# Sample tile's low parts packed beside its high parts for a two-pass 128-column matmul, with SBUF buffers re-placed to make room

A Trainium2 kernel in raw Bass, reviewed for correctness before it was run.

## The reference

~~~python
import jax, jax.numpy as jnp
from jax import lax
import numpy as np
D_MODEL = 1024
BATCH = 1
SEQ = 1024
DEPTH = 1
DEC_BATCH = 1
DEC_SEQ = 64
PAST_LEN = 256
CHUNK = 64
N_META = 16
D_CONV = D_MODEL // 2
CONV_WIDTH = 3
RET_HEADS = 4
RET_HEAD_DIM = 128
D_RET = RET_HEADS * RET_HEAD_DIM
D_MIX = D_CONV + D_RET
D_FF = 4 * D_MODEL
ROPE_BASE = 10000.0
NORM_EPS = 1e-6
GN_EPS = 1e-5
D_IN = 3 * D_CONV + 4 * D_RET
IN_SPLITS = (D_CONV, 2 * D_CONV, 3 * D_CONV, 3 * D_CONV + D_RET, 3 * D_CONV + 2 * D_RET, 3 * D_CONV + 3 * D_RET)
kernel_name = "hymba_shortconv_retnet_stream_step"
def rmsnorm(x, w):
    xf = x.astype(jnp.float32)
    y = xf * lax.rsqrt(jnp.mean(xf * xf, axis=-1, keepdims=True) + NORM_EPS)
    return (y * w.astype(jnp.float32)).astype(x.dtype)
def rotary(x, pos):
    half = RET_HEAD_DIM // 2
    inv_freq = ROPE_BASE ** (-jnp.arange(half, dtype=jnp.float32) / half)
    ang = pos[:, None] * inv_freq[None, :]
    cos = jnp.cos(ang)[None, :, None, :]
    sin = jnp.sin(ang)[None, :, None, :]
    x1, x2 = x[..., :half], x[..., half:]
    return jnp.concatenate([x1 * cos - x2 * sin, x1 * sin + x2 * cos], axis=-1)
def retention_log_gamma():
    return jnp.log(1.0 - 2.0 ** (-5.0 - jnp.arange(RET_HEADS, dtype=jnp.float32)))
def retention_block(q, k, v, s, log_gamma):
    L = q.shape[1]
    idx = jnp.arange(L, dtype=jnp.float32)
    diff = idx[:, None] - idx[None, :]
    decay = jnp.where(diff[None] >= 0,
                      jnp.exp(jnp.maximum(diff, 0.0)[None] * log_gamma[:, None, None]), 0.0)
    scores = jnp.einsum("bihd,bjhd->bhij", q, k) * decay[None]
    inner = jnp.einsum("bhij,bjhe->bihe", scores, v)
    cross_decay = jnp.exp((idx + 1.0)[:, None] * log_gamma[None, :])
    cross = jnp.einsum("bihd,bhde->bihe", q, s) * cross_decay[None, :, :, None]
    k_decay = jnp.exp((L - 1.0 - idx)[:, None] * log_gamma[None, :])
    s_new = jnp.exp(L * log_gamma)[None, :, None, None] * s + jnp.einsum(
        "bjhd,bjhe,jh->bhde", k, v, k_decay)
    return inner + cross, s_new
def retention_seq(q, k, v, s, lead):
    log_gamma = retention_log_gamma()
    outs = []
    if lead > 0:
        o, s = retention_block(q[:, :lead], k[:, :lead], v[:, :lead], s, log_gamma)
        outs.append(o)
        q, k, v = q[:, lead:], k[:, lead:], v[:, lead:]
    bsz, T = q.shape[0], q.shape[1]
    if T <= CHUNK:
        o, s = retention_block(q, k, v, s, log_gamma)
        outs.append(o)
    else:
        nc = T // CHUNK
        def to_chunks(a):
            return a.reshape(bsz, nc, CHUNK, RET_HEADS, RET_HEAD_DIM).transpose(1, 0, 2, 3, 4)
        def step(state, qkv):
            qc, kc, vc = qkv
            oc, state = retention_block(qc, kc, vc, state, log_gamma)
            return state, oc
        s, o = lax.scan(step, s, (to_chunks(q), to_chunks(k), to_chunks(v)))
        outs.append(o.transpose(1, 0, 2, 3, 4).reshape(bsz, T, RET_HEADS, RET_HEAD_DIM))
    o = jnp.concatenate(outs, axis=1) if len(outs) > 1 else outs[0]
    return o, s
def hybrid_layer(h, pos, conv_hist, ret_state, lead,
                 norm_mix_w, w_in, conv_w, ret_gn_w, w_out, norm_ffn_w, w_up, w_down):
    bsz, T, _ = h.shape
    hn = rmsnorm(h, norm_mix_w)
    proj = hn @ w_in
    xt, b_gate, c_gate, q, k, v, g = jnp.split(proj, IN_SPLITS, axis=-1)
    ucat = jnp.concatenate([conv_hist.astype(h.dtype), c_gate * xt], axis=1)
    conv_y = conv_w[0] * ucat[:, :T] + conv_w[1] * ucat[:, 1:T + 1] + conv_w[2] * ucat[:, 2:]
    conv_out = b_gate * conv_y
    new_hist = ucat[:, T:]
    def heads(a):
        return a.astype(jnp.float32).reshape(bsz, T, RET_HEADS, RET_HEAD_DIM)
    qh = rotary(heads(q), pos)
    kh = rotary(heads(k), pos) * (RET_HEAD_DIM ** -0.5)
    vh = heads(v)
    o, new_state = retention_seq(qh, kh, vh, ret_state.astype(jnp.float32), lead)
    mu = jnp.mean(o, axis=-1, keepdims=True)
    var = jnp.mean(jnp.square(o - mu), axis=-1, keepdims=True)
    o = ((o - mu) * lax.rsqrt(var + GN_EPS)).reshape(bsz, T, D_RET) * ret_gn_w.astype(jnp.float32)
    ret_out = (jax.nn.silu(g.astype(jnp.float32)) * o).astype(h.dtype)
    h = h + jnp.concatenate([conv_out, ret_out], axis=-1) @ w_out
    f = jnp.square(jax.nn.relu(rmsnorm(h, norm_ffn_w) @ w_up)) @ w_down
    return h + f, new_hist, new_state.astype(h.dtype)
def setup_inputs(seed: int = 0) -> dict:
    key = jax.random.key(seed)
    ks = jax.random.split(key, 14)
    f32 = jnp.float32
    return {
        "x_prompt": jax.random.normal(ks[0], (BATCH, SEQ, D_MODEL), f32),
        "x_sample": jax.random.normal(ks[1], (DEC_BATCH, DEC_SEQ, D_MODEL), f32),
        "state_conv": jax.random.normal(ks[2], (DEPTH, DEC_BATCH, CONV_WIDTH - 1, D_CONV), f32),
        "state_ret": 0.5 * jax.random.normal(ks[3], (DEPTH, DEC_BATCH, RET_HEADS, RET_HEAD_DIM, RET_HEAD_DIM), f32),
        "meta_tokens": jax.random.normal(ks[4], (N_META, D_MODEL), f32),
        "norm_mix_w": 1.0 + 0.02 * jax.random.normal(ks[5], (DEPTH, D_MODEL), f32),
        "w_in": jax.random.normal(ks[6], (DEPTH, D_MODEL, D_IN), f32) * D_MODEL ** -0.5,
        "conv_w": jax.random.normal(ks[7], (DEPTH, CONV_WIDTH, D_CONV), f32) * CONV_WIDTH ** -0.5,
        "ret_gn_w": 1.0 + 0.02 * jax.random.normal(ks[8], (DEPTH, D_RET), f32),
        "w_out": jax.random.normal(ks[9], (DEPTH, D_MIX, D_MODEL), f32) * D_MIX ** -0.5,
        "norm_ffn_w": 1.0 + 0.02 * jax.random.normal(ks[10], (DEPTH, D_MODEL), f32),
        "w_up": jax.random.normal(ks[11], (DEPTH, D_MODEL, D_FF), f32) * D_MODEL ** -0.5,
        "w_down": jax.random.normal(ks[12], (DEPTH, D_FF, D_MODEL), f32) * D_FF ** -0.5,
        "norm_final_w": 1.0 + 0.02 * jax.random.normal(ks[13], (D_MODEL,), f32),
    }
def reference(x_prompt, x_sample, state_conv, state_ret, meta_tokens, norm_mix_w, w_in, conv_w,
              ret_gn_w, w_out, norm_ffn_w, w_up, w_down, norm_final_w):
    bp = x_prompt.shape[0]
    meta = jnp.broadcast_to(meta_tokens[None].astype(x_prompt.dtype), (bp, N_META, D_MODEL))
    hp = jnp.concatenate([meta, x_prompt], axis=1)
    pos_p = jnp.arange(hp.shape[1], dtype=jnp.float32) - float(N_META)
    hs = x_sample
    pos_s = jnp.arange(x_sample.shape[1], dtype=jnp.float32) + float(PAST_LEN)
    zero_hist = jnp.zeros((bp, CONV_WIDTH - 1, D_CONV), x_prompt.dtype)
    zero_ret = jnp.zeros((bp, RET_HEADS, RET_HEAD_DIM, RET_HEAD_DIM), jnp.float32)
    conv_p, ret_p, conv_s, ret_s = [], [], [], []
    for l in range(DEPTH):
        params = (norm_mix_w[l], w_in[l], conv_w[l], ret_gn_w[l], w_out[l], norm_ffn_w[l], w_up[l], w_down[l])
        hp, cp, rp = hybrid_layer(hp, pos_p, zero_hist, zero_ret, N_META, *params)
        hs, cs, rs = hybrid_layer(hs, pos_s, state_conv[l], state_ret[l], 0, *params)
        conv_p.append(cp)
        ret_p.append(rp)
        conv_s.append(cs)
        ret_s.append(rs)
    y_prompt = rmsnorm(hp[:, N_META:], norm_final_w)
    y_sample = rmsnorm(hs, norm_final_w)
    return (y_prompt, y_sample, jnp.stack(conv_p), jnp.stack(ret_p), jnp.stack(conv_s), jnp.stack(ret_s))
_drawn_inputs = setup_inputs
def setup_inputs(seed=0):
    import zlib
    import numpy as np
    out = dict(_drawn_inputs(seed))
    spreads = {}
    factors = {'ret_gn_w': 21.857, 'norm_ffn_w': 10.561, 'norm_final_w': 20.413, 'state_conv': 5.04}
    for name, (base, spread) in spreads.items():
        noise = np.random.default_rng([zlib.crc32(name.encode()), seed]).standard_normal(out[name].shape)
        drawn = base * np.exp(spread * noise) if base else spread * noise
        out[name] = __import__('jax').numpy.asarray(drawn.astype(out[name].dtype))
    for name, factor in factors.items():
        out[name] = (out[name] * factor).astype(out[name].dtype)
    return out
~~~

## The kernel before

This version passed the check below.

Parts that the change does not touch are left out, as marked.

~~~python
from contextlib import ExitStack
import numpy as np
import concourse.bass as bass
from concourse import mybir
F32 = mybir.dt.float32
F32R = mybir.dt.float32r
ALU = mybir.AluOpType
ACT = mybir.ActivationFunctionType
P = 128
D = 1024
SEQ = 1024
SAMPLE = 64
PAST = 256
META = 16
DC = 512
HEADS = 4
HD = 128
FF = 4 * D
DIN = 3 * DC + 4 * HEADS * HD
EPS = 1e-6
GN_EPS = 1e-5
KT = D // P
TX = META + SEQ + SAMPLE
TY = SEQ + SAMPLE
TILES = (TY + P - 1) // P
XTILES = (TX + P - 1) // P
BLK = 368
CGX = [(0, 368), (368, 368), (736, 368)]
CGQ = [(16, 352), (368, 368), (736, 368)]
CGY = [(0, 368), (368, 368), (736, 352)]
CONV = [(0, SEQ, META - 2), (SEQ, SAMPLE, META + SEQ)]
UNITS = [("v", 3 * DC + 2 * DC, CGX), ("k", 3 * DC + DC, CGX), ("q", 3 * DC, CGQ),
         ("g", 3 * DC + 3 * DC, CGQ), ("xt", 0, CGX), ("c", 2 * DC, CGX), ("b", DC, CGQ)]
NU = len(UNITS)
HALVES = 2 * NU
STEPS = ["vA", "vB", "vC", "kC", "UC", "kA", "UA", "sC", "sA", "oC", "oA", "kB", "UB", "tC", "tA",
         "sB", "oB", "tB"]
FIRST = {"vA": (2, 0), "vB": (2, 1), "vC": (2, 2), "kC": (2, 3), "UC": (2, 4), "kA": (2, 5), "UA": (3, 0)}
AFTER = {(1, 1): "vA", (1, 2): "vB", (1, 3): "vC", (2, 2): "kC", (2, 3): "UC", (2, 4): "kA",
         (2, 5): "UA", (3, 2): "sC", (3, 3): "sA", (3, 4): "oC", (3, 5): "oA", (4, 0): "kB",
         (4, 1): "UB", (4, 2): "tC", (4, 3): "tA", (4, 4): "sB", (5, 1): "oB", (5, 5): "tB"}
NS = len(STEPS)
AFTER_FIRST = {**{at: s for at, s in AFTER.items() if s not in FIRST}, **{at: s for s, at in FIRST.items()}}
BY_ACT = ["vA", "vB", "vC", "kC", "kA", "kB"]
BY_DVE = [s for s in STEPS if s not in BY_ACT]
ACT_UNITS = ["v", "g", "xt"]
DVE_UNITS = ["k", "q", "c", "b"]
MIX_PARTS = ["tC", "tA", "tB", 0, 1, 2]
KORDER = [4, 5, 6, 7, 0, 1, 2, 3]
GROUPS = 8
FT = FF // GROUPS // P
# ... lines 52 to 73 left out
def build(nc, x_prompt, x_sample, state_conv, state_ret, meta_tokens, norm_mix_w, w_in, conv_w, ret_gn_w,
# ... lines 75 to 77 left out
    with ctx:
        base = (nc.sbuf_base + 31) // 32 * 32
        place = {"at": base}
        def region(size):
            at = place["at"]
            place["at"] = at + (size + 31) // 32 * 32
            return at
        def sb(name, shape, at, dt=F32):
            return nc.alloc_sbuf_tensor_at(name, shape, dt, offset=at)
        r1 = region(2 * KT * TX * 4)
        hn_hi = sb("hn_hi", [P, KT, TX], r1, F32R)
        hn_lo = sb("hn_lo", [P, KT, TX], r1 + KT * TX * 4, F32R)
        wo_hi = sb("wo_hi", [P, KT, D], r1, F32R)
        wo_lo = sb("wo_lo", [P, KT, D], r1 + KT * TX * 4, F32R)
        f_hi = sb("f_hi", [P, FT, TY], r1, F32R)
        f_lo = sb("f_lo", [P, FT, TY], r1 + FT * TY * 4, F32R)
        wd_hi = sb("wd_hi", [P, FT, D], r1 + 2 * FT * TY * 4, F32R)
        wd_lo = sb("wd_lo", [P, FT, D], r1 + 2 * FT * TY * 4 + FT * D * 4, F32R)
        r2 = region(2 * KT * TY * 4)
        xr = sb("xr", [P, 4, D], r2)
        mid_hi = sb("mid_hi", [P, KT, TY], r2, F32R)
        mid_lo = sb("mid_lo", [P, KT, TY], r2 + KT * TY * 4, F32R)
        ws_hi = sb("ws_hi", [P, 2, 4, P], region(4096), F32R)
        ws_lo = sb("ws_lo", [P, 2, 4, P], region(4096), F32R)
        raw = sb("raw", [P, 4, 512], region(8192))
        normw = sb("normw", [P, D], region(4096))
        ident = sb("ident", [P, P], region(512))
        bn = sb("bn", [P, 4, 6], region(96))
        mv = sb("mv", [P, 2], region(8))
        gs = sb("gs", [P, 3, 4], region(48))
        small = sb("small", [P, 4, 4], region(64))
        inv_ms = sb("inv_ms", [P, TILES], region(36))
        eps = sb("eps", [P, 1], region(4))
        r3 = place["at"]
        v_tok = sb("v_tok", [P, 10, HD], region(10 * HD * 4))
        u = sb("u", [P, TX + 2], region((TX + 2) * 4))
        y = sb("y", [P, TY], region(TY * 4))
        cos_t = sb("cos_t", [P, TX], region(TX * 4))
        sin_t = sb("sin_t", [P, TX], region(TX * 4))
        qT = sb("qT", [P, TY], region(TY * 4))
        kT = sb("kT", [P, TX], region(TX * 4))
        vg = sb("vg", [P, TX], region(TX * 4))
        sm = sb("sm", [P, 4, P], region(2048))
        kd = sb("kd", [P, 4, HD], region(2048))
        on = sb("on", [P, 4, HD], region(2048))
        st = sb("st", [P, 5, HD], region(2560))
        smC = sb("smC", [P, SAMPLE], region(256))
        onC = sb("onC", [P, HD], region(512))
        kdC = sb("kdC", [P, 2, HD], region(1024))
        s_in = sb("s_in", [P, HD], region(512))
        s_new = sb("s_new", [P, HD], region(512))
        rot = sb("rot", [P, BLK], region(BLK * 4))
        hc = sb("hc", [P, NCONST], region(NCONST * 4))
        gnw = sb("gnw", [P, 1], region(4))
        cw = sb("cw", [P, 3], region(12))
        hist = sb("hist", [P, 2], region(8))
        ncp = sb("ncp", [P, HEADS, 2], region(32))
        ncs = sb("ncs", [P, HEADS, 2], region(32))
        end2 = place["at"]
        place["at"] = r3
        kx_hi = sb("kx_hi", [P, 2, 4, P], region(4096), F32R)
        kx_lo = sb("kx_lo", [P, 2, 4, P], region(4096), F32R)
        junk = sb("junk", [P, D], region(4096))
        place["at"] = r3
        h = sb("h", [P, TILES, D], region(TILES * D * 4))
        hw = sb("hw", [P, 2, D], region(2 * D * 4))
        rl = sb("rl", [P, 2, BLK], region(2 * BLK * 4))
        sq = sb("sq", [P, 2, BLK], region(2 * BLK * 4))
        assert max(end2, place["at"]) <= nc.sbuf_usable_end, (end2, place["at"], nc.sbuf_usable_end)
        ps = [ctx.enter_context(nc.psum_tensor(f"ps{n}", [P, 512], F32)) for n in range(8)]
        T_PAIRS = [(2, 5), (6, 7)]
        RET = [6, 7]
        OUT_PAIRS = [(4, 5), (6, 7)]
        def T3(t):
            return [(0, 1), (2, 3)][t % 2] if t < TILES - 1 else (6, 7)
        DOWN_PAIRS = [(0, 1), (2, 3), (6, 7)]
        def sem(name):
            return ctx.enter_context(nc.semaphore(name))
# ... lines 156 to 208 left out
        NX = 3
# ... lines 210 to 226 left out
        X_COUNT = []
# ... lines 228 to 237 left out
        H_OUT = HALVES * HEADS
        H_FFN = H_OUT + 2 * KT
        FFN_ORDER = []
# ... lines 241 to 243 left out
        NF = len(FFN_ORDER)
# ... lines 245 to 253 left out
        def _(sp):
            def load_x(t):
                if t >= 4:
                    sp.wait_ge(xt_done, t - 3)
                for src, at, n in x_rows(t):
                    sp.dma_start(xr[at:at + n, t % 4, :], src).then_inc(x_in[t % 4], 16)
            def load_in(i, n, slot=None):
                off = UNITS[n // 2][1] + i * P
                s = n % 2 if slot is None else slot
                sp.dma_start(raw[:, s, :].rearrange("p (k c) -> p k c", k=4),
                             w_in_t[:, 4 * (n % 2):4 * (n % 2) + 4, bass.ds(off, P)]).then_inc(raw_in[s], 16)
            def iteration(i, first):
                for n in range(HALVES):
# ... lines 267 to 269 left out
                    if n == 3:
                        sp.wait_ge(proj_dve, NX + i * 12)
                        sp.dma_start(hc[:, :], c_head[bass.ds(i, 1), :, :].rearrange("a p c -> p (a c)")).then_inc(head_in, 16)
                        sp.dma_start(s_in[:, :], state_ret[0, 0, bass.ds(i, 1), :, :].rearrange("a p c -> p (a c)")).then_inc(head_in, 16)
                        sp.dma_start(gnw[:, :], ret_gn_w[0:1, bass.ds(i * P, P)].rearrange("a p -> p a")).then_inc(head_in, 16)
                        sp.dma_start(cw[:, :], conv_w[0, :, bass.ds(i * P, P)].rearrange("w p -> p w"), allow_slow_non_contiguous=True).then_inc(head_in, 16)
                        sp.dma_start(hist[:, :], state_conv[0, 0, :, bass.ds(i * P, P)].rearrange("w p -> p w"), allow_slow_non_contiguous=True).then_inc(head_in, 16)
                    if n == 9:
                        sp.wait_ge(ret_dve, i * len(BY_DVE) + n_dve("UC"))
                        sp.dma_start(new_ret_sample[0, 0, bass.ds(i, 1), :, :].rearrange("a p c -> p (a c)"), s_new[:, :]).then_inc(s_new_out, 16)
                    if n == 12:
                        sp.wait_ge(ret_dve, i * len(BY_DVE) + n_dve("UB"))
                        sp.dma_start(new_ret_prompt[0, 0, bass.ds(i, 1), :, :].rearrange("a p c -> p (a c)"), st[:, 8 % 5, :]).then_inc(s_end_out, 16)
            load_x(0)
            sp.dma_start(normw[:, :], norm_mix_w[0:1, :].broadcast_to([P, D])).then_inc(const_in, 16)
            sp.dma_start(ident[:, :], c_ident).then_inc(const_in, 16)
            load_x(1)
            load_x(2)
            load_in(0, 0)
            load_in(0, 1)
            load_x(3)
            load_in(0, 2, slot=2)
            load_in(0, 3, slot=3)
            sp.dma_start(cos_t[:, :], c_cos).then_inc(rope_in, 16)
            sp.dma_start(sin_t[:, :], c_sin).then_inc(rope_in, 16)
            for t in range(4, XTILES):
                load_x(t)
            sp.wait_ge(xn_ready, XTILES)
            sp.dma_start(normw[:, :], norm_ffn_w[0:1, :].broadcast_to([P, D])).then_inc(normw_in, 16)
            iteration(0, True)
            with sp.Fori(1, HEADS) as i:
                iteration(i, False)
            def load_out(m):
                s, _ = raw_slot(H_OUT + m)
                if m >= 2:
                    sp.wait_ge(w_split, H_OUT + m - 3)
                k, nh = KORDER[m // 2], m % 2
                sp.dma_start(raw[:, s, :], w_out_t[:, k, nh * 512:nh * 512 + 512]).then_inc(raw_in[s], 16)
            for m in range(2 * KT):
                load_out(m)
            sp.wait_ge(mix_ready, len(MIX_PARTS) * HEADS)
            sp.wait_ge(s_new_out, 1 + 16 * HEADS)
            sp.wait_ge(s_end_out, 1 + 16 * HEADS)
            sp.dma_start(h[:, 0:2, :], xp_d[0:2 * P, :].rearrange("(t p) n -> p t n", p=P)).then_inc(h_in, 16)
            for w in range(2):
                sp.dma_start(new_conv_prompt[0, 0].rearrange("w (i p) -> p i w", p=P)[:, :, w], ncp[:, :, w],
                             allow_slow_non_contiguous=True).then_inc(conv_out, 16)
                sp.dma_start(new_conv_sample[0, 0].rearrange("w (i p) -> p i w", p=P)[:, :, w], ncs[:, :, w],
                             allow_slow_non_contiguous=True).then_inc(conv_out, 16)
            sp.dma_start(h[:, 2:8, :], xp_d[2 * P:, :].rearrange("(t p) n -> p t n", p=P)).then_inc(h_rest_in, 16)
            sp.wait_ge(conv_out, 64)
            sp.dma_start(h[0:SAMPLE, 8, :], xs_d).then_inc(h_rest_in, 16)
            def load_ffn(g, kind, a, half, n, extra):
                s, _ = raw_slot(n)
                sp.wait_ge(w_split, n - 3 + extra)
                if kind == "wd":
                    src = w_down_t[:, bass.ds(g * FT + a, 1), half * 512:half * 512 + 512].rearrange("p a c -> p (a c)")
                    sp.dma_start(raw[:, s, :], src).then_inc(raw_in[s], 16)
                else:
                    col = (g * FT + a + (FT if kind == "next" else 0)) * P
                    sp.dma_start(raw[:, s, :].rearrange("p (k c) -> p k c", k=4),
                                 w_up_t[:, 4 * half:4 * half + 4, bass.ds(col, P)]).then_inc(raw_in[s], 16)
            def group(g, last):
                for kind, a, half in FFN_ORDER:
# ... lines 334 to 337 left out
            with sp.Fori(0, GROUPS - 1) as g:
                group(g, False)
            sp.wait_ge(hw_ready, TILES)
            sp.dma_start(normw[:, :], norm_final_w.rearrange("(a n) -> a n", a=1).broadcast_to([P, D])).then_inc(normw_in, 16)
            group(GROUPS - 1, True)
            for t in range(TILES):
                sp.wait_ge(y_ready, t + 1)
                dst = y_prompt[0, t * P:(t + 1) * P, :] if t < SEQ // P else y_sample[0]
                sp.dma_start(dst, hw[0:rows(t), t % 2, :]).then_inc(y_out[t % 2], 16)
            sp.wait_ge(y_out[0], 16 * ((TILES + 1) // 2))
            sp.wait_ge(y_out[1], 16 * (TILES // 2))
        @block.scalar
        def _(act):
            def split_in(i, n, first_v=False):
                s = n % 2
                act.wait_ge(raw_in[s], 16 * (i * NU + n // 2 + (1 if first_v else 0)))
# ... lines 354 to 377 left out
            def take_v(i, j, count):
                act.wait_ge(proj_done, count)
                col, n = CGX[j]
                act.activation(vg[:, col:col + n], ps[j][:, 0:n], ACT.Copy).then_inc(proj_act, 1)
            act.wait_ge(eps_ready, 1)
            act.activation(small[:, 3, 3:4], eps[:, :], ACT.Sqrt)
# ... lines 384 to 398 left out
            def take_unit(i, uname, j):
# ... lines 400 to 411 left out
                else:
# ... lines 413 to 416 left out
                    else:
                        m = META + SEQ - col
                        act.activation(u[:, col:col + m], bank[:, 0:m], ACT.Copy)
                        act.activation(u[:, col + m + 2:TX + 2], bank[:, m:n], ACT.Copy).then_inc(proj_act, 1)
            def take_step(i, name):
                bank = ps[RET[STEPS.index(name) % 2]]
# ... lines 423 to 427 left out
                elif name == "vC":
                    act.activation(v_tok[0:META, 8, :], bank[0:META, 0:HD], ACT.Copy)
                    act.activation(v_tok[0:SAMPLE, 9, :], bank[0:SAMPLE, HD:2 * HD], ACT.Copy).then_inc(ret_act, 1)
                elif name == "kC":
                    act.wait_ge(head_in, 16 * 5 * (i + 1))
                    act.activation(kdC[0:META, 0, :], bank[0:META, 0:HD], ACT.Copy, scale=hc[0:META, C_KMETA:C_KMETA + 1])
                    act.activation(kdC[0:SAMPLE, 1, :], bank[0:SAMPLE, HD:2 * HD], ACT.Copy,
                                   scale=hc[0:SAMPLE, C_KSAMP:C_KSAMP + 1]).then_inc(ret_act, 1)
                elif name in ("kA", "kB"):
                    act.activation(kd[:, :, :], bank[:, :].rearrange("p (c e) -> p c e", c=4), ACT.Copy,
# ... lines 438 to 442 left out
                elif name in ("tC", "tA", "tB"):
                    act.wait_ge(ret_dve, i * len(BY_DVE) + n_dve(name))
                    col, n = {"tC": (SEQ, SAMPLE), "tA": (0, 512), "tB": (512, 512)}[name]
                    src = onC[:, 0:SAMPLE] if name == "tC" else on[:, :, :].rearrange("p c e -> p (c e)")
                    act.activation(mid_hi[:, bass.ds(i + 4, 1), col:col + n].rearrange("p a c -> p (a c)"), src, ACT.Copy).then_inc(mix_hi_ready, 1)
            def tap0(i):
                act.wait_ge(proj_dve, NX + i * 12 + 9)
                act.wait_ge(head_in, 16 * 5 * (i + 1))
                act.activation(u[:, META + SEQ:META + SEQ + 2], hist[:, :], ACT.Copy).then_inc(act_step, 1)
                act.wait_ge(act_step, i + 1)
                for a, w, s in CONV:
# ... lines 454 to 503 left out
            def split_ffn(g, kind, a, half):
# ... lines 505 to 507 left out
                if kind == "wd":
                    act.activation(wd_hi[:, a, half * 512:half * 512 + 512], raw[:, s, :], ACT.Copy).then_inc(w_hi, 1)
                else:
                    act.activation(ws_hi[:, half], raw[:, s, :].rearrange("p (k c) -> p k c", k=4), ACT.Copy).then_inc(w_hi, 1)
# ... lines 512 to 516 left out
            def group(g, last):
                for p in range(8):
                    if 1 <= p:
                        if p % 2 == 1:
                            act.wait_ge(w_used, NU * HEADS + FT * g + p // 2 + 1)
                        else:
                            act.wait_ge(up_done, 12 * g + 3 * (p // 2))
                        split_ffn(g, *FFN_ORDER[2 * p - 2])
                        split_ffn(g, *FFN_ORDER[2 * p - 1])
                    if p % 2 == 1:
                        a = p // 2
                        for j in range(3):
                            n = 3 * a + j
                            w = CGY[j][1]
                            act.wait_ge(up_done, 12 * g + n + 1)
                            act.activation(rl[:, n % 2, 0:w], ps[a % 2 * 3 + j][:, 0:w], ACT.Relu).then_inc(relu_done, 1)
                            act.wait_ge(sq_done, 12 * g + n + 1)
                            act.activation(f_hi[:, a, CGY[j][0]:CGY[j][0] + w], sq[:, n % 2, 0:w], ACT.Copy).then_inc(f_hi_ready, 1)
                if not last:
                    act.wait_ge(up_done, 12 * g + 12)
# ... lines 537 to 547 left out
        def _(dve):
            chain = {"n": 0, "base": 0}
            def link(ins):
                chain["n"] += 1
                ins.then_inc(dve_step, 1)
                dve.wait_ge(dve_step, chain["n"] + chain["base"])
            def mean_square(src, n, slot):
                dve.bn_stats(bn[0:n, 0, :], src[:, 0:512])
                link(dve.bn_stats(bn[0:n, 1, :], src[:, 512:1024]))
# ... lines 557 to 561 left out
            def split_in(i, n):
                dve.wait_ge(w_hi, i * HALVES + n + 1)
                s = n % 2
                dve.tensor_tensor(ws_lo[:, s], raw[:, s, :].rearrange("p (k c) -> p k c", k=4),
                                  ws_hi[:, s].bitcast(F32), ALU.subtract).then_inc(w_split, 1)
            dve.sem_inc(proj_dve, NX)
            dve.sem_inc(down_taken, 2)
# ... lines 569 to 573 left out
            def normed(t):
# ... lines 575 to 577 left out
                dve.scalar_tensor_tensor(xr[0:n, t % 4, :], xr[0:n, t % 4, :], small[0:n, t % 4, 2:3], normw[0:n, :],
                                         ALU.mult, ALU.mult).then_inc(xn_ready, 1)
            def lo_parts(t):
                n = xrows(t)
# ... lines 582 to 587 left out
            def split_first_k(half):
                dve.wait_ge(w_hi, 3 + half)
                dve.tensor_tensor(kx_lo[:, half], raw[:, 2 + half, :].rearrange("p (k c) -> p k c", k=4),
                                  kx_hi[:, half].bitcast(F32), ALU.subtract).then_inc(w_split, 1)
            link(dve.memset(onC[:, :], 0.0))
            names = [x[0] for x in UNITS]
            def rotary(dst, bank, col, n, at, before):
                dve.tensor_tensor(dst[:, at:at + n], bank[:, 0:n], cos_t[:, col:col + n], ALU.mult)
                dve.wait_ge(proj_dve, before)
# ... lines 597 to 600 left out
            for t in range(XTILES):
# ... lines 602 to 610 left out
                    dve.wait_ge(rope_in, 32)
                if t == 5:
                    dve.wait_ge(proj_done, 2)
                    rotary(kT, ps[3], *CGX[0], CGX[0][0], NX).then_inc(proj_dve, 1)
            dve.wait_ge(proj_done, 4)
            rotary(kT, ps[4], *CGX[1], CGX[1][0], NX + 1).then_inc(proj_dve, 1)
            split_in(0, 4)
            dve.wait_ge(proj_done, 6)
            rotary(kT, ps[5], *CGX[2], CGX[2][0], NX + 2).then_inc(proj_dve, 1)
            def take_unit(i, uname, j):
                un = names.index(uname)
                dve.wait_ge(proj_done, i * 3 * NU + 3 * un + j + 1)
                bank = ps[un % 2 * 3 + j]
                col, n = UNITS[un][2][j]
                if uname == "k":
                    rotary(kT, bank, col, n, col, NX + i * 12 + j).then_inc(proj_dve, 1)
                elif uname == "q":
                    rotary(qT, bank, col, n, col - META, NX + i * 12 + 3 + j).then_inc(proj_dve, 1)
                elif uname == "c":
                    dve.wait_ge(proj_act, i * 9 + 6 + j + 1)
                    m = min(n, META + SEQ - col)
                    ins = dve.tensor_tensor(u[:, col:col + m], bank[:, 0:m], u[:, col:col + m], ALU.mult)
                    if m < n:
                        ins = dve.tensor_tensor(u[:, col + m + 2:TX + 2], bank[:, m:n], u[:, col + m + 2:TX + 2], ALU.mult)
                    ins.then_inc(proj_dve, 1)
                else:
                    a = col - META
                    dve.tensor_tensor(y[:, a:a + n], bank[:, 0:n], y[:, a:a + n], ALU.mult).then_inc(proj_dve, 1)
                    dve.wait_ge(mix_hi_ready, i * 6 + 3 + j + 1)
                    sl = (slice(None), bass.ds(i, 1), slice(a, a + n))
                    dve.tensor_tensor(mid_lo[sl].rearrange("p a c -> p (a c)"), y[:, a:a + n],
                                      mid_hi[sl].rearrange("p a c -> p (a c)").bitcast(F32), ALU.subtract).then_inc(mix_ready, 1)
            def conv(i):
                dve.wait_ge(tap0_ready, i + 1)
                dve.tensor_copy(ncp[:, bass.ds(i, 1), :].rearrange("p a c -> p (a c)"), u[:, META + SEQ - 2:META + SEQ])
                dve.tensor_copy(ncs[:, bass.ds(i, 1), :].rearrange("p a c -> p (a c)"), u[:, TX:TX + 2])
                for tap in (1, 2):
                    for a, w, s in CONV:
                        ins = dve.scalar_tensor_tensor(y[:, a:a + w], u[:, s + tap:s + tap + w], cw[:, tap:tap + 1],
                                                       y[:, a:a + w], ALU.mult, ALU.add)
                    link(ins)
            def take_step(i, name):
                bank = ps[RET[STEPS.index(name) % 2]]
                dve.wait_ge(ret_done, i * NS + n_step(name))
                if name == "UC":
# ... lines 656 to 658 left out
                    dve.scalar_tensor_tensor(s_new[:, :], s_in[:, :], hc[:, C_G64:C_G64 + 1], bank[:, HD:2 * HD],
                                             ALU.mult, ALU.add).then_inc(ret_dve, 1)
                elif name in ("UA", "UB"):
                    if name == "UA":
                        dve.wait_ge(s_end_out, 1 + 16 * i)
                    c0 = 0 if name == "UA" else 4
                    for c in range(c0, c0 + 4):
                        ins = dve.scalar_tensor_tensor(st[:, (c + 1) % 5, :], st[:, c % 5, :], hc[:, C_G128:C_G128 + 1],
                                                       bank[:, (c - c0) * HD:(c - c0 + 1) * HD], ALU.mult, ALU.add)
                        if c < c0 + 3:
                            link(ins)
                    ins.then_inc(ret_dve, 1)
                elif name == "sC":
                    dve.tensor_tensor(smC[0:SAMPLE, :], bank[0:SAMPLE, 0:SAMPLE], hc[0:SAMPLE, 0:SAMPLE], ALU.mult).then_inc(ret_dve, 1)
                elif name in ("sA", "sB"):
                    mask = hc[:, 0:P].rearrange("p (a j) -> p a j", a=1).broadcast_to([P, 4, P])
                    dve.tensor_tensor(sm[:, :, :], bank[:, :].rearrange("p (c j) -> p c j", c=4), mask, ALU.mult).then_inc(ret_dve, 1)
                elif name in ("oC", "oA", "oB"):
                    w, n = (1, SAMPLE) if name == "oC" else (4, P)
# ... lines 678 to 688 left out
                    ins = dve.tensor_scalar(small[0:n, 0, 0:w], tot, hc[0:n, C_C2:C_C2 + 1], GN_EPS, ALU.mult, ALU.add)
                    ins.then_inc(var_ready, 1)
                    dve.wait_ge(gsd_ready, i * 3 + ["oC", "oA", "oB"].index(name) + 1)
                    link(dve.reciprocal(small[0:n, 2, 0:w], small[0:n, 1, 0:w]))
                    link(dve.tensor_scalar(small[0:n, 3, 0:w], small[0:n, 2, 0:w], hc[0:n, C_C:C_C + 1], None, ALU.mult))
                    for c in range(w):
                        dst = onC[0:n, :] if name == "oC" else on[:, c, :]
                        ins = dve.tensor_scalar(dst, bank[0:n, c * HD:(c + 1) * HD], gs[0:n, 0, c:c + 1], small[0:n, 3, c:c + 1],
                                                ALU.subtract, ALU.mult)
                    ins.then_inc(ret_dve, 1)
                elif name in ("tC", "tA", "tB"):
                    dve.wait_ge(proj_act, i * 9 + 6)
                    col, n = {"tC": (SEQ, SAMPLE), "tA": (0, 512), "tB": (512, 512)}[name]
                    og = onC[:, 0:SAMPLE] if name == "tC" else on[:, :, :].rearrange("p c e -> p (c e)")
                    dve.scalar_tensor_tensor(og, bank[:, 0:n], gnw[:, 0:1], vg[:, META + col:META + col + n],
                                             ALU.mult, ALU.mult).then_inc(ret_dve, 1)
                    dve.wait_ge(mix_hi_ready, i * 6 + MIX_PARTS.index(name) + 1)
                    sl = (slice(None), bass.ds(i + 4, 1), slice(col, col + n))
                    dve.tensor_tensor(mid_lo[sl].rearrange("p a c -> p (a c)"), og,
                                      mid_hi[sl].rearrange("p a c -> p (a c)").bitcast(F32), ALU.subtract).then_inc(mix_ready, 1)
            def split_out(m):
                dve.wait_ge(w_hi, H_OUT + m + 1)
                s, _ = raw_slot(H_OUT + m)
                sl = (slice(None), m // 2, slice(m % 2 * 512, m % 2 * 512 + 512))
                dve.tensor_tensor(wo_lo[sl], raw[:, s, :], wo_hi[sl].bitcast(F32), ALU.subtract).then_inc(w_split, 1)
            def iteration(i, first, last):
                after = AFTER_FIRST if first else AFTER
                for un in range(2 if first else 0, NU):
                    for b in range(6):
# ... lines 718 to 731 left out
            LINKS = 32
# ... lines 733 to 740 left out
            for m in range(4, 2 * KT):
                split_out(m)
            dve.wait_ge(normw_in, 16)
            def residual(t):
                n = rows(t)
                dve.wait_ge(out_done, t + 1)
                if t == 0:
                    dve.wait_ge(h_in, 16)
                if t == 2:
                    dve.wait_ge(h_rest_in, 32)
                pair = OUT_PAIRS[t % 2]
                for nh in range(2):
                    sl = slice(nh * 512, nh * 512 + 512)
                    ins = dve.tensor_tensor(h[0:n, t, sl], ps[pair[nh]][0:n, :], h[0:n, t, sl], ALU.add)
                ins.then_inc(out_taken, 1)
                dve.wait_ge(out_taken, t + 1)
                if t >= 2:
                    dve.wait_ge(ht_done, t - 1)
                dve.tensor_tensor(hw[0:n, t % 2, :], h[0:n, t, :], normw[0:n, :], ALU.mult).then_inc(hw_ready, 1)
            def inverse_ms(t):
                n = rows(t)
                link(mean_square(h[0:n, t, :], n, 0))
                dve.reciprocal(inv_ms[0:n, t:t + 1], small[0:n, 0, 0:1]).then_inc(ms2_ready, 1)
            def ht_lo(t):
                n = rows(t)
# ... lines 766 to 771 left out
            def split_ffn(g, kind, a, half):
# ... lines 773 to 775 left out
                if kind == "wd":
                    sl = (slice(None), a, slice(half * 512, half * 512 + 512))
                    dve.tensor_tensor(wd_lo[sl], raw[:, s, :], wd_hi[sl].bitcast(F32), ALU.subtract).then_inc(w_split, 1)
                else:
                    dve.tensor_tensor(ws_lo[:, half], raw[:, s, :].rearrange("p (k c) -> p k c", k=4),
                                      ws_hi[:, half].bitcast(F32), ALU.subtract).then_inc(w_split, 1)
            residual(0)
            residual(1)
# ... lines 784 to 795 left out
            inverse_ms(TILES - 1)
            def take_down(g, t, last):
                n = rows(t)
                pair = DOWN_PAIRS[t % 3]
                for nh in range(2):
                    sl = slice(nh * 512, nh * 512 + 512)
                    dve.wait_ge(down_done, 2 * (9 * g + t) + nh + 1)
                    ins = dve.scalar_tensor_tensor(h[0:n, t, sl], ps[pair[nh]][0:n, :], inv_ms[0:n, t:t + 1], h[0:n, t, sl],
                                                   ALU.mult, ALU.add)
                    if last and nh == 0:
                        link(ins)
                        dve.bn_stats(bn[0:n, 0, :], h[0:n, t, sl])
                ins.then_inc(down_taken, 1)
            def group(g, last):
                for p in range(8):
                    if 1 <= p:
                        split_ffn(g, *FFN_ORDER[2 * p - 2])
                        split_ffn(g, *FFN_ORDER[2 * p - 1])
                    if p % 2 == 1:
                        a = p // 2
                        for j in range(3):
                            n = 3 * a + j
                            w = CGY[j][1]
                            sl = (slice(None), a, slice(CGY[j][0], CGY[j][0] + w))
                            dve.wait_ge(relu_done, 12 * g + n + 1)
                            dve.tensor_tensor(sq[:, n % 2, 0:w], rl[:, n % 2, 0:w], rl[:, n % 2, 0:w], ALU.mult).then_inc(sq_done, 1)
                            dve.wait_ge(f_hi_ready, 12 * g + n + 1)
                            dve.tensor_tensor(f_lo[sl], sq[:, n % 2, 0:w], f_hi[sl].bitcast(F32), ALU.subtract).then_inc(f_ready, 1)
                if not last:
                    split_ffn(g, "next", 0, 0)
                    split_ffn(g, "next", 0, 1)
                for t in range(TILES):
                    take_down(g, t, last)
                    if last:
                        n = rows(t)
                        dve.wait_ge(down_taken, 2 + 9 * g + t + 1)
                        link(dve.bn_stats(bn[0:n, 1, :], h[0:n, t, 512:1024]))
# ... lines 833 to 837 left out
                        dve.scalar_tensor_tensor(hw[0:n, t % 2, :], h[0:n, t, :], small[0:n, t % 4, 2:3], normw[0:n, :],
                                                 ALU.mult, ALU.mult).then_inc(y_ready, 1)
            with dve.Fori(0, GROUPS - 1) as g:
                group(g, False)
            dve.wait_ge(normw_in, 32)
            group(GROUPS - 1, True)
        @block.tensor
        def _(pe):
            def passes(out, a_hi, a_lo, b_hi, b_lo, start, stop):
                pe.matmul(out, a_hi, b_hi, start=start, stop=False)
                pe.matmul(out, a_hi, b_lo, start=False, stop=False)
                return pe.matmul(out, a_lo, b_hi, start=False, stop=stop)
            def transposed_x(t):
                n = xrows(t)
                pe.wait_ge(xn_ready, t + 1)
                if t >= 2:
                    pe.wait_ge(hn_ready, t - 1)
                for k in range(KT):
                    last = pe.transpose(ps[T_PAIRS[t % 2][k // 4]][:, k % 4 * n:k % 4 * n + n],
                                        xr[0:n, t % 4, k * P:(k + 1) * P], ident[0:n, 0:n])
                last.then_inc(xt_done, 1)
            pe.wait_ge(warm_ready, 1)
# ... lines 860 to 973 left out
                        if (un, 3 * half + 2) in after:
                            step(i, after[un, 3 * half + 2])
            iteration(0, True)
            with pe.Fori(1, HEADS) as i:
                iteration(i, False)
            def out_part(t, i, k):
                n = rows(t)
                for nh in range(2):
                    sl = slice(nh * 512, nh * 512 + 512)
                    last = passes(ps[OUT_PAIRS[t % 2][nh]][0:n, :], mid_hi[:, k, t * P:t * P + n], mid_lo[:, k, t * P:t * P + n],
                                  wo_hi[:, i, sl], wo_lo[:, i, sl], start=i == 0, stop=i == KT - 1)
                return last
            def transposed(t):
                n = rows(t)
                pe.wait_ge(hw_ready, t + 1)
                if t == TILES - 1:
                    pe.wait_ge(out_taken, TILES - 1)
                elif t >= 2:
                    pe.wait_ge(ht_ready, t - 1)
# ... lines 993 to 997 left out
            for i, k in enumerate(KORDER):
                pe.wait_ge(w_split, H_OUT + 2 * i + 2)
                pe.wait_ge(mix_ready, len(MIX_PARTS) * HEADS - (3 if k >= 4 else 0))
                for t in range(2):
                    last = out_part(t, i, k)
# ... lines 1003 to 1014 left out
            def group(g, first):
# ... lines 1016 to 1046 left out
                for t in range(TILES):
                    n = rows(t)
                    if t == 0:
                        pe.wait_ge(w_split, ffn_half("wd", 3, 1) + 1 + g * NF)
                    pe.wait_ge(f_ready, 12 * g + 9 + 1 + (t * P + n - 1) // BLK)
                    if t == 1:
                        pe.wait_ge(relu_done, 12 * g + 10)
                    elif t == 2:
                        pe.wait_ge(down_taken, 2 + 9 * g)
                    elif t >= 3:
                        pe.wait_ge(down_taken, 2 + 9 * g + t - 2)
                    for nh in range(2):
                        sl = slice(nh * 512, nh * 512 + 512)
                        for a in range(FT):
                            last = passes(ps[DOWN_PAIRS[t % 3][nh]][0:n, :], f_hi[:, a, t * P:t * P + n],
                                          f_lo[:, a, t * P:t * P + n], wd_hi[:, a, sl], wd_lo[:, a, sl],
                                          start=a == 0, stop=a == FT - 1)
                        last.then_inc(down_done, 1)
            group(0, True)
            with pe.Fori(1, GROUPS) as g:
                group(g, False)
_INS = ["x_prompt", "x_sample", "state_conv", "state_ret", "meta_tokens", "norm_mix_w", "w_in", "conv_w", "ret_gn_w",
        "w_out", "norm_ffn_w", "w_up", "w_down", "norm_final_w"]
_OUTS = [(1, SEQ, D), (1, SAMPLE, D), (1, 1, 2, DC), (1, 1, HEADS, HD, HD), (1, 1, 2, DC), (1, 1, HEADS, HD, HD)]
def kernel(**inputs):
# ... lines 1072 to 1075 left out
    for name, a in [(n, np.ascontiguousarray(inputs[n])) for n in _INS] + list(constants().items()):
        arrays[f"in_{name}"] = a
        args.append(nc.dram_tensor(f"in_{name}", a.shape, mybir.dt.from_np(a.dtype), kind="ExternalInput").ap())
    for i, shape in enumerate(_OUTS):
        args.append(nc.dram_tensor(f"out_{i}", shape, F32, kind="ExternalOutput").ap())
# ... lines 1081 to 1084 left out
~~~

## The change

The last token tile has only 64 rows, so its three-pass high/low matmul uses half of the array's columns. The change stores the sample's low parts directly after its high parts in `mid_hi` and `f_hi`. One stationary operand of 128 columns then carries both, two passes replace three, and the vector engine adds the two partition halves of the result. Room for the wider buffers comes from placing `kd`, `kdC`, `s_in` and `s_new` over `normw`, moving `sq` into the tail of the first region, and loading `norm_ffn_w` after the heads are finished.

~~~diff
--- before.py
+++ after.py
@@ -21,8 +21,9 @@
 GN_EPS = 1e-5
 KT = D // P
 TX = META + SEQ + SAMPLE
 TY = SEQ + SAMPLE
+TP = TY + SAMPLE
 TILES = (TY + P - 1) // P
 XTILES = (TX + P - 1) // P
 BLK = 368
 CGX = [(0, 368), (368, 368), (736, 368)]
@@ -88,20 +89,27 @@
         hn_hi = sb("hn_hi", [P, KT, TX], r1, F32R)
         hn_lo = sb("hn_lo", [P, KT, TX], r1 + KT * TX * 4, F32R)
         wo_hi = sb("wo_hi", [P, KT, D], r1, F32R)
         wo_lo = sb("wo_lo", [P, KT, D], r1 + KT * TX * 4, F32R)
-        f_hi = sb("f_hi", [P, FT, TY], r1, F32R)
-        f_lo = sb("f_lo", [P, FT, TY], r1 + FT * TY * 4, F32R)
-        wd_hi = sb("wd_hi", [P, FT, D], r1 + 2 * FT * TY * 4, F32R)
-        wd_lo = sb("wd_lo", [P, FT, D], r1 + 2 * FT * TY * 4 + FT * D * 4, F32R)
-        r2 = region(2 * KT * TY * 4)
+        f_hi = sb("f_hi", [P, FT, TP], r1, F32R)
+        f_lo = sb("f_lo", [P, FT, SEQ], r1 + FT * TP * 4, F32R)
+        wd_hi = sb("wd_hi", [P, FT, D], r1 + FT * (TP + SEQ) * 4, F32R)
+        wd_lo = sb("wd_lo", [P, FT, D], r1 + FT * (TP + SEQ + D) * 4, F32R)
+        sq = sb("sq", [P, 2, BLK], r1 + FT * (TP + SEQ + 2 * D) * 4)
+        assert FT * (TP + SEQ + 2 * D) + 2 * BLK <= 2 * KT * TX
+        r2 = region(KT * (TP + TY) * 4)
         xr = sb("xr", [P, 4, D], r2)
-        mid_hi = sb("mid_hi", [P, KT, TY], r2, F32R)
-        mid_lo = sb("mid_lo", [P, KT, TY], r2 + KT * TY * 4, F32R)
+        mid_hi = sb("mid_hi", [P, KT, TP], r2, F32R)
+        mid_lo = sb("mid_lo", [P, KT, TY], r2 + KT * TP * 4, F32R)
         ws_hi = sb("ws_hi", [P, 2, 4, P], region(4096), F32R)
         ws_lo = sb("ws_lo", [P, 2, 4, P], region(4096), F32R)
         raw = sb("raw", [P, 4, 512], region(8192))
-        normw = sb("normw", [P, D], region(4096))
+        r_norm = region(4096)
+        normw = sb("normw", [P, D], r_norm)
+        kd = sb("kd", [P, 4, HD], r_norm)
+        kdC = sb("kdC", [P, 2, HD], r_norm + 2048)
+        s_in = sb("s_in", [P, HD], r_norm + 3072)
+        s_new = sb("s_new", [P, HD], r_norm + 3584)
         ident = sb("ident", [P, P], region(512))
         bn = sb("bn", [P, 4, 6], region(96))
         mv = sb("mv", [P, 2], region(8))
         gs = sb("gs", [P, 3, 4], region(48))
@@ -117,16 +125,12 @@
         qT = sb("qT", [P, TY], region(TY * 4))
         kT = sb("kT", [P, TX], region(TX * 4))
         vg = sb("vg", [P, TX], region(TX * 4))
         sm = sb("sm", [P, 4, P], region(2048))
-        kd = sb("kd", [P, 4, HD], region(2048))
         on = sb("on", [P, 4, HD], region(2048))
         st = sb("st", [P, 5, HD], region(2560))
         smC = sb("smC", [P, SAMPLE], region(256))
         onC = sb("onC", [P, HD], region(512))
-        kdC = sb("kdC", [P, 2, HD], region(1024))
-        s_in = sb("s_in", [P, HD], region(512))
-        s_new = sb("s_new", [P, HD], region(512))
         rot = sb("rot", [P, BLK], region(BLK * 4))
         hc = sb("hc", [P, NCONST], region(NCONST * 4))
         gnw = sb("gnw", [P, 1], region(4))
         cw = sb("cw", [P, 3], region(12))
@@ -141,9 +145,8 @@
         place["at"] = r3
         h = sb("h", [P, TILES, D], region(TILES * D * 4))
         hw = sb("hw", [P, 2, D], region(2 * D * 4))
         rl = sb("rl", [P, 2, BLK], region(2 * BLK * 4))
-        sq = sb("sq", [P, 2, BLK], region(2 * BLK * 4))
         assert max(end2, place["at"]) <= nc.sbuf_usable_end, (end2, place["at"], nc.sbuf_usable_end)
         ps = [ctx.enter_context(nc.psum_tensor(f"ps{n}", [P, 512], F32)) for n in range(8)]
         T_PAIRS = [(2, 5), (6, 7)]
         RET = [6, 7]
@@ -294,9 +297,8 @@
             sp.dma_start(sin_t[:, :], c_sin).then_inc(rope_in, 16)
             for t in range(4, XTILES):
                 load_x(t)
             sp.wait_ge(xn_ready, XTILES)
-            sp.dma_start(normw[:, :], norm_ffn_w[0:1, :].broadcast_to([P, D])).then_inc(normw_in, 16)
             iteration(0, True)
             with sp.Fori(1, HEADS) as i:
                 iteration(i, False)
             def load_out(m):
@@ -310,8 +312,9 @@
             sp.wait_ge(mix_ready, len(MIX_PARTS) * HEADS)
             sp.wait_ge(s_new_out, 1 + 16 * HEADS)
             sp.wait_ge(s_end_out, 1 + 16 * HEADS)
             sp.dma_start(h[:, 0:2, :], xp_d[0:2 * P, :].rearrange("(t p) n -> p t n", p=P)).then_inc(h_in, 16)
+            sp.dma_start(normw[:, :], norm_ffn_w[0:1, :].broadcast_to([P, D])).then_inc(normw_in, 16)
             for w in range(2):
                 sp.dma_start(new_conv_prompt[0, 0].rearrange("w (i p) -> p i w", p=P)[:, :, w], ncp[:, :, w],
                              allow_slow_non_contiguous=True).then_inc(conv_out, 16)
                 sp.dma_start(new_conv_sample[0, 0].rearrange("w (i p) -> p i w", p=P)[:, :, w], ncs[:, :, w],
@@ -616,8 +619,11 @@
             rotary(kT, ps[4], *CGX[1], CGX[1][0], NX + 1).then_inc(proj_dve, 1)
             split_in(0, 4)
             dve.wait_ge(proj_done, 6)
             rotary(kT, ps[5], *CGX[2], CGX[2][0], NX + 2).then_inc(proj_dve, 1)
+            def mix_lo(k, dst, at, src, col, n):
+                hi = mid_hi[:, bass.ds(k, 1), col:col + n].rearrange("p a c -> p (a c)").bitcast(F32)
+                return dve.tensor_tensor(dst[:, bass.ds(k, 1), at:at + n].rearrange("p a c -> p (a c)"), src, hi, ALU.subtract)
             def take_unit(i, uname, j):
                 un = names.index(uname)
                 dve.wait_ge(proj_done, i * 3 * NU + 3 * un + j + 1)
                 bank = ps[un % 2 * 3 + j]
@@ -636,11 +642,13 @@
                 else:
                     a = col - META
                     dve.tensor_tensor(y[:, a:a + n], bank[:, 0:n], y[:, a:a + n], ALU.mult).then_inc(proj_dve, 1)
                     dve.wait_ge(mix_hi_ready, i * 6 + 3 + j + 1)
-                    sl = (slice(None), bass.ds(i, 1), slice(a, a + n))
-                    dve.tensor_tensor(mid_lo[sl].rearrange("p a c -> p (a c)"), y[:, a:a + n],
-                                      mid_hi[sl].rearrange("p a c -> p (a c)").bitcast(F32), ALU.subtract).then_inc(mix_ready, 1)
+                    m = min(n, SEQ - a)
+                    ins = mix_lo(i, mid_lo, a, y[:, a:a + m], a, m)
+                    if m < n:
+                        ins = mix_lo(i, mid_hi, TY, y[:, SEQ:TY], SEQ, SAMPLE)
+                    ins.then_inc(mix_ready, 1)
             def conv(i):
                 dve.wait_ge(tap0_ready, i + 1)
                 dve.tensor_copy(ncp[:, bass.ds(i, 1), :].rearrange("p a c -> p (a c)"), u[:, META + SEQ - 2:META + SEQ])
                 dve.tensor_copy(ncs[:, bass.ds(i, 1), :].rearrange("p a c -> p (a c)"), u[:, TX:TX + 2])
@@ -702,11 +710,10 @@
                     og = onC[:, 0:SAMPLE] if name == "tC" else on[:, :, :].rearrange("p c e -> p (c e)")
                     dve.scalar_tensor_tensor(og, bank[:, 0:n], gnw[:, 0:1], vg[:, META + col:META + col + n],
                                              ALU.mult, ALU.mult).then_inc(ret_dve, 1)
                     dve.wait_ge(mix_hi_ready, i * 6 + MIX_PARTS.index(name) + 1)
-                    sl = (slice(None), bass.ds(i + 4, 1), slice(col, col + n))
-                    dve.tensor_tensor(mid_lo[sl].rearrange("p a c -> p (a c)"), og,
-                                      mid_hi[sl].rearrange("p a c -> p (a c)").bitcast(F32), ALU.subtract).then_inc(mix_ready, 1)
+                    dst, at = (mid_hi, TY) if name == "tC" else (mid_lo, col)
+                    mix_lo(i + 4, dst, at, og, col, n).then_inc(mix_ready, 1)
             def split_out(m):
                 dve.wait_ge(w_hi, H_OUT + m + 1)
                 s, _ = raw_slot(H_OUT + m)
                 sl = (slice(None), m // 2, slice(m % 2 * 512, m % 2 * 512 + 512))
@@ -751,8 +758,11 @@
                 pair = OUT_PAIRS[t % 2]
                 for nh in range(2):
                     sl = slice(nh * 512, nh * 512 + 512)
                     ins = dve.tensor_tensor(h[0:n, t, sl], ps[pair[nh]][0:n, :], h[0:n, t, sl], ALU.add)
+                    if t == TILES - 1:
+                        link(ins)
+                        ins = dve.tensor_tensor(h[0:n, t, sl], ps[pair[nh]][n:2 * n, :], h[0:n, t, sl], ALU.add)
                 ins.then_inc(out_taken, 1)
                 dve.wait_ge(out_taken, t + 1)
                 if t >= 2:
                     dve.wait_ge(ht_done, t - 1)
@@ -801,8 +811,12 @@
                     sl = slice(nh * 512, nh * 512 + 512)
                     dve.wait_ge(down_done, 2 * (9 * g + t) + nh + 1)
                     ins = dve.scalar_tensor_tensor(h[0:n, t, sl], ps[pair[nh]][0:n, :], inv_ms[0:n, t:t + 1], h[0:n, t, sl],
                                                    ALU.mult, ALU.add)
+                    if t == TILES - 1:
+                        link(ins)
+                        ins = dve.scalar_tensor_tensor(h[0:n, t, sl], ps[pair[nh]][n:2 * n, :], inv_ms[0:n, t:t + 1],
+                                                       h[0:n, t, sl], ALU.mult, ALU.add)
                     if last and nh == 0:
                         link(ins)
                         dve.bn_stats(bn[0:n, 0, :], h[0:n, t, sl])
                 ins.then_inc(down_taken, 1)
@@ -815,13 +829,17 @@
                         a = p // 2
                         for j in range(3):
                             n = 3 * a + j
                             w = CGY[j][1]
-                            sl = (slice(None), a, slice(CGY[j][0], CGY[j][0] + w))
+                            col, m = CGY[j][0], min(w, SEQ - CGY[j][0])
                             dve.wait_ge(relu_done, 12 * g + n + 1)
                             dve.tensor_tensor(sq[:, n % 2, 0:w], rl[:, n % 2, 0:w], rl[:, n % 2, 0:w], ALU.mult).then_inc(sq_done, 1)
                             dve.wait_ge(f_hi_ready, 12 * g + n + 1)
-                            dve.tensor_tensor(f_lo[sl], sq[:, n % 2, 0:w], f_hi[sl].bitcast(F32), ALU.subtract).then_inc(f_ready, 1)
+                            ins = dve.tensor_tensor(f_lo[:, a, col:col + m], sq[:, n % 2, 0:m],
+                                                    f_hi[:, a, col:col + m].bitcast(F32), ALU.subtract)
+                            if m < w:
+                                ins = dve.tensor_tensor(f_hi[:, a, TY:TP], sq[:, n % 2, m:w], f_hi[:, a, SEQ:TY].bitcast(F32), ALU.subtract)
+                            ins.then_inc(f_ready, 1)
                 if not last:
                     split_ffn(g, "next", 0, 0)
                     split_ffn(g, "next", 0, 1)
                 for t in range(TILES):
@@ -846,8 +864,11 @@
             def passes(out, a_hi, a_lo, b_hi, b_lo, start, stop):
                 pe.matmul(out, a_hi, b_hi, start=start, stop=False)
                 pe.matmul(out, a_hi, b_lo, start=False, stop=False)
                 return pe.matmul(out, a_lo, b_hi, start=False, stop=stop)
+            def passes_sample(out, a_hi_lo, b_hi, b_lo, start, stop):
+                pe.matmul(out, a_hi_lo, b_hi, start=start, stop=False)
+                return pe.matmul(out, a_hi_lo, b_lo, start=False, stop=stop)
             def transposed_x(t):
                 n = xrows(t)
                 pe.wait_ge(xn_ready, t + 1)
                 if t >= 2:
@@ -979,8 +1000,12 @@
             def out_part(t, i, k):
                 n = rows(t)
                 for nh in range(2):
                     sl = slice(nh * 512, nh * 512 + 512)
+                    if t == TILES - 1:
+                        last = passes_sample(ps[OUT_PAIRS[t % 2][nh]][:, :], mid_hi[:, k, SEQ:TP], wo_hi[:, i, sl],
+                                             wo_lo[:, i, sl], start=i == 0, stop=i == KT - 1)
+                        continue
                     last = passes(ps[OUT_PAIRS[t % 2][nh]][0:n, :], mid_hi[:, k, t * P:t * P + n], mid_lo[:, k, t * P:t * P + n],
                                   wo_hi[:, i, sl], wo_lo[:, i, sl], start=i == 0, stop=i == KT - 1)
                 return last
             def transposed(t):
@@ -1057,8 +1082,12 @@
                         pe.wait_ge(down_taken, 2 + 9 * g + t - 2)
                     for nh in range(2):
                         sl = slice(nh * 512, nh * 512 + 512)
                         for a in range(FT):
+                            if t == TILES - 1:
+                                last = passes_sample(ps[DOWN_PAIRS[t % 3][nh]][:, :], f_hi[:, a, SEQ:TP], wd_hi[:, a, sl],
+                                                     wd_lo[:, a, sl], start=a == 0, stop=a == FT - 1)
+                                continue
                             last = passes(ps[DOWN_PAIRS[t % 3][nh]][0:n, :], f_hi[:, a, t * P:t * P + n],
                                           f_lo[:, a, t * P:t * P + n], wd_hi[:, a, sl], wd_lo[:, a, sl],
                                           start=a == 0, stop=a == FT - 1)
                         last.then_inc(down_done, 1)
~~~

## The check

The check is the build for the chip, then a run in the instruction-level simulator with its race detector on. The run must end, and the outputs must be finite and agree with the reference within bounds. The ways it can end:

A. it passes
B. a data race: two accesses to the same memory (SBUF, PSUM or DRAM) that nothing orders, a PSUM bank conflict among them
C. a semaphore race: a wait that different increments can meet, or an increment or clear that is not ordered with a wait and can change what the wait sees
D. deadlock or hang: instructions wait on each other for ever, whether the build finds the cycle, the simulator stops, or the run times out
E. NaN or inf turns up in an output or on the way
F. wrong values: finite, but they differ from the reference by more than the check allows
G. a read of memory that was never written or still holds another tile's data, or an access out of bounds
H. the build refuses the kernel: no space, an operand or instruction that the hardware rules do not allow, or a check of the builder such as low-precision accumulation
I. the chip stops the program with an error

## The review, before the run

**Space.** The first region holds 2·8·1104 = 17664 words. The new contents need 4·(1152+1024+2048)+736 = 17632, so the assert holds. `r2` grows by 2048 bytes, while the late phase loses `sq` (2944 bytes) and the head phase loses 4096. The total falls, so it fits.

**`normw` shared with `kd`, `kdC`, `s_in`, `s_new`.**
- The last reads of `norm_mix_w` end with `xn_ready`. SP waits `sp.wait_ge(xn_ready, XTILES)` before `iteration(0, True)`, so the `s_in` load comes after them.
- ACT writes `kdC` only after `head_in`, and `kd` comes later on the same engine. `s_new` is written by DVE only after its own `head_in` wait.
- The `norm_ffn_w` load follows `mix_ready` at 24 and the `s_new_out` wait. `mix_ready` still gets 6 increments per head, and its last ones follow PE's final reads of `kd`.
- DVE waits `normw_in` 16 after the weight splits. SP needs nothing later than those to reach the load, so there is no cycle.

**`sq` in region 1.** It spans bytes 67584 to 70528 and overlaps the last 512 bytes of `wo_lo`, which ends at 68096. Its first write follows `relu_done`, hence `up_done`. The old `f_hi` write over `wo_hi` hung on the same chain. Safe.

**Shifted head buffers.** `ncp` and `ncs` now lie under `rl`. Relu follows tile 2's wait for `h_rest_in` 32, whose last load SP issues after `conv_out` 64. `on`, `st` and the start of `hc` now lie under `hw`, whose first write follows `h_in` and so `mix_ready`. Safe.

**Shapes.**
- For `b`, j=2: a=720, n=368, m=304, then 64 sample columns.
- For `f`, j=2: col=736, m=288, and `sq` 288:352 pairs with `f_hi` SEQ:TY.
- The stationary slice SEQ:TP is 128 columns. PE waits `f_ready` 12g+12 for the last tile.
- The write into `f_hi[:, a, TY:TP]` follows `f_hi_ready`, so it is ordered after the previous group's reads.

**PSUM and numerics.** The sample tile writes all 128 partitions of banks 4/5 or 6/7, and the old bank waits cover them. `out_taken` and `down_taken` sit on the last reader. Reading PSUM at 64:128 into `h` at 0:64 involves only one SBUF start quadrant. The extra lo·lo term only adds accuracy.

**`link` inside the FFN loop: least trusted.** `take_down` now does `link(ins)` for `t == TILES - 1`, once per `nh`, whether or not `last` is set. The second `scalar_tensor_tensor` then reads the same `h[0:n, t, sl]` that the first wrote.

`link` counts in Python: `chain["n"] += 1`, then `dve.wait_ge(dve_step, chain["n"] + chain["base"])`. The visible loop is only `with dve.Fori(0, GROUPS - 1) as g: group(g, False)`. Its body is traced once and nothing sets `chain["base"]` from `g`. Before the change, none of the visible code of this loop called `link`, so no correction was needed.

Let S be the count on entry. The body waits for S+1 and S+2 on every trip.
- Trip 0 is correct.
- On trip 1 `dve_step` already stands at S+2, so both waits pass at once. The second instruction reads and rewrites `h[0:64, 8, 0:512]` while the first may still be in the pipeline.
- After seven trips the semaphore is at S+14 while Python believes S+2. Every `link` in `group(GROUPS - 1, True)` is then met 12 increments early, including the ones before the `bn_stats` reads.

The Trainium skill's VectorE page says the pipeline drain does not make a same-engine read-after-write safe. The kernel itself guards every other such dependency with a semaphore. A race detector should report the `h` access on the loop's second trip. All `dve_step` increments come in order from one engine, so this is missing data ordering rather than an ambiguous semaphore. The residual's new `link` is straight-line code and counts correctly.

Chances: A 8%, B 79%, C 5%, D 1%, E 1%, F 3%, G 1%, H 2%, I 0%.

Forecast: B

## The result

The version failed with a data race.

~~~text
RaceCondition: Single-core race (core 0)
READ(h_99) without proper synchronization with prior op WRITE(h_99) which is DVE instruction #759, but this READ is only synchronized with DVE instructions through #754.
Prior Instruction I-2879 : DVE TensorScalarPtr wait:S[down_done]>=R[DVE_tmp_2876] out=[dt.float32@h_99_set+8192:[[9216, 64], [1, 512]]] in=[dt.float32@ps6_set:[[512, 64], [1, 512]], dt.float32@inv_ms_74_set+8:[[9, 64], [1, 1]], dt.float32@h_99_set+8192:[[9216, 64], [1, 512]]] op0=AluOpType.mult reverse0=False op1=AluOpType.add reverse1=False apply_transpose=False is_tensor_scalar_addr=False is_scalar_tensor_tensor=True is_tensor_tensor_scan=False negate_second_output=False  update:S[dve_step]++1
Current Instruction I-2881 : DVE TensorScalarPtr wait:S[dve_step]>=177 out=[dt.float32@h_99_set+8192:[[9216, 64], [1, 512]]] in=[dt.float32@ps6_set+32768:[[512, 64], [1, 512]], dt.float32@inv_ms_74_set+8:[[9, 64], [1, 1]], dt.float32@h_99_set+8192:[[9216, 64], [1, 512]]] op0=AluOpType.mult reverse0=False op1=AluOpType.add reverse1=False apply_transpose=False is_tensor_scalar_addr=False is_scalar_tensor_tensor=True is_tensor_tensor_scan=False negate_second_output=False 
~~~

## The repair

A later version passed the same check. Against the failing version:

~~~diff
--- before.py
+++ after.py
@@ -849,20 +849,24 @@
                         dve.wait_ge(down_taken, 2 + 9 * g + t + 1)
                         link(dve.bn_stats(bn[0:n, 1, :], h[0:n, t, 512:1024]))
                         from_stats(n, t % 4).then_inc(fin_ms, 1)
                         dve.wait_ge(fin_sd, t + 1)
                         link(dve.reciprocal(small[0:n, t % 4, 2:3], small[0:n, t % 4, 1:2]))
                         if t >= 2:
                             dve.wait_ge(y_out[t % 2], 16 * (t // 2))
                         dve.scalar_tensor_tensor(hw[0:n, t % 2, :], h[0:n, t, :], small[0:n, t % 4, 2:3], normw[0:n, :],
                                                  ALU.mult, ALU.mult).then_inc(y_ready, 1)
+            start = chain["n"]
             with dve.Fori(0, GROUPS - 1) as g:
+                chain["base"] = g * 2
                 group(g, False)
+            assert chain["n"] == start + 2
+            chain.update(n=start + (GROUPS - 1) * 2, base=0)
             dve.wait_ge(normw_in, 32)
             group(GROUPS - 1, True)
         @block.tensor
         def _(pe):
             def passes(out, a_hi, a_lo, b_hi, b_lo, start, stop):
                 pe.matmul(out, a_hi, b_hi, start=start, stop=False)
                 pe.matmul(out, a_hi, b_lo, start=False, stop=False)
                 return pe.matmul(out, a_lo, b_hi, start=False, stop=stop)
             def passes_sample(out, a_hi_lo, b_hi, b_lo, start, stop):
~~~

## Why

The fault lies where `link` meets a rolled loop. For `t == TILES - 1`, the changed `take_down` runs `link(ins)` and then a second `scalar_tensor_tensor`, which reads the `h[0:n, t, sl]` that the first one wrote. This happens once per `nh`, so twice per call of `group`, whether or not `last` is set.

`link` forms its target while the code is built: `chain["n"] += 1`, then `dve.wait_ge(dve_step, chain["n"] + chain["base"])`. The loop `with dve.Fori(0, GROUPS - 1) as g:` builds its body once for seven trips. In the failing version nothing in that loop ties `chain["base"]` to `g`.

The tool text shows this directly. The prior instruction waits on a register, `S[down_done]>=R[DVE_tmp_2876]`, because that target depends on `g`. The current one waits on the constant `S[dve_step]>=177`.

The operands identify the place:
- `h_99_set+8192` is 8·1024, so tile 8 and `nh` 0.
- `inv_ms_74_set+8` is tile 8 again.
- `ps6` is `DOWN_PAIRS[8 % 3][0]`.
- `ps6_set+32768` is 64·512, so partition 64, the second half.

This is the first of the body's two links, so the count on entry is 176. The trip-by-trip arithmetic follows.
- On the first trip the 177th increment is the prior instruction's own, and the wait orders the pair.
- Each trip adds two, so the second trip starts at 178. From there the wait for 177 is already met and orders nothing.
- The report therefore comes from a later trip than the first. The text does not say which.

The figure #754 can be counted out. Before tile 8, PE waits for `down_taken` at `2 + 9 * g + t - 2`, which is 2+9g+6. Tile 5's last instruction brings it there.

The `down_done` wait carries that ordering back to DVE. After tile 5 come two instructions for tile 6, two for tile 7 and the first for tile 8, which makes 754 + 5 = 759. The only real ordering left is the one through PE, and `dve_step` adds none.

In the repair, `chain["base"] = g * 2` makes the targets 176+2g+1 and 176+2g+2, which are the values each trip really produces. This cures the missing order; it does not hide it.

`chain.update(n=start + (GROUPS - 1) * 2, base=0)` sets the build-time count to start+14 after seven trips. In the failing version the build-time count there is start+2, so the `link` waits of `group(GROUPS - 1, True)` stand 12 below the true count. No run above shows a report from that group, so that part is worked out from the code and was not observed. `assert chain["n"] == start + 2` only guards the constant 2.

The rest of the change plays no part: `passes_sample`, the packed `mid_hi` and `f_hi`, the buffers placed over `normw`, the moved `sq` and the later `norm_ffn_w` load. The repair leaves all of it, and that version passes. The new `link` in `residual` is straight-line code and also stays.

The evidence does not settle whether any value would have come out wrong, nor whether the `nh` 1 pair would have been reported too. Its wait for 178 is stale in the same way.

## On a chip

The reported pair may do no harm on a chip: by the hold model on the Trainium skill's VectorE page, the second instruction is held until the first finishes, because its PSUM input starts at partition 64 and the preceding PSUM read started at partition 0. The same stale count also voids every `link` in `group(GROUPS - 1, True)`, including the one between `reciprocal` into `small[0:n, t % 4, 2:3]` and the next instruction's use of it as a scalar; the page measured such a `[P,1]` result, from `tensor_reduce`, read stale, so wrong outputs are likely there. This rests on that page and the code; neither was run on a chip.

## The review in hindsight

The review was right in letter and cause. The deciding step was to ask where `link` gets its target and how often the body is built: "Its body is traced once and nothing sets `chain["base"]` from `g`." It then compared S+1 with the S+2 already reached and named `h[0:64, 8, 0:512]`, which are the bytes in the message. It also saw that a stale wait fed by one engine's ordered increments is missing data order, which separates B from C.

One weakness is real, though it does not touch the forecast. The review says the second instruction rewrites `h` "while the first may still be in the pipeline" and supports this with the read-after-write rule. It did not weigh that the second instruction reads `ps[pair[nh]][n:2 * n, :]`, another PSUM quadrant, which the same page's model treats as held. The stronger case for harm was the last group's `link` calls, which it mentioned only in passing.

The claim that the detector would report on the second trip is reasonable, but the message names no trip.

## What to carry to other kernels

When a change adds a counted semaphore step inside a rolled loop, work out the wait target for the second trip: where the semaphore keeps counting up across trips, a target fixed at build time orders only the first. Carry the loop variable into the target, and after the loop advance the build-time count by trips times steps, with an assertion on the steps per trip. In a race report, a constant wait beside register waits in the same loop body is a reason to check for this fault, though a constant wait on a one-time event can be right.
